# A change to a kernel

A Trainium2 kernel in raw Bass. Each change is traced through the code before it is run; then its result is given, and at the end why.

## The inputs

From the reference program:

~~~python
D_MODEL = 1024
BATCH = 1
SEQ = 256
DEPTH = 1
DEC_BATCH = 8
DEC_SEQ = 4
PAST_LEN = 2048
PAGE_SIZE = 128
MIX_WIDTH = D_MODEL
GDN_HEADS = 4
GDN_DK = 128
GDN_DV = MIX_WIDTH // 2 // GDN_HEADS
GLA_HEADS = 4
GLA_DK = 64
GLA_DV = (MIX_WIDTH - GDN_HEADS * GDN_DV) // GLA_HEADS
GLA_GATE_RANK = 16
GLA_GATE_NORMALIZER = 16.0
CONV_WIDTH = 4
CHUNK = 64
N_EXPERTS = 32
TOP_K = 4
D_FF = D_MODEL
SWIGLU_LIMIT = 7.0
SWIGLU_ALPHA = 1.702
MOE_BLOCK = 128
RMS_EPS = 1e-6
L2_EPS = 1e-6
GDN_QK_W = GDN_HEADS * GDN_DK
GDN_V_W = GDN_HEADS * GDN_DV
GDN_CONV_CH = 2 * GDN_QK_W + GDN_V_W
GLA_QK_W = GLA_HEADS * GLA_DK
GLA_V_W = GLA_HEADS * GLA_DV
IN_SPLITS = (GDN_CONV_CH, GDN_V_W, GDN_HEADS, GDN_HEADS, GLA_QK_W, GLA_QK_W, GLA_V_W, GLA_V_W, GLA_GATE_RANK)
IN_DIM = sum(IN_SPLITS)
kernel_name = "hymba_gdn_gla_moe_step"
_drawn_inputs = setup_inputs
def setup_inputs(seed: int = 0) -> dict:
    key = jax.random.key(seed)
    ks = jax.random.split(key, 24)
    f32 = jnp.float32
    L, D = DEPTH, D_MODEL
    def nrm(k, shape, scale):
        return jax.random.normal(k, shape, f32) * scale
    dt = jnp.exp(jax.random.uniform(ks[9], (L, GDN_HEADS), f32, np.log(1e-3), np.log(1e-1)))
    return {
        "x_prompt": nrm(ks[0], (BATCH, SEQ, D), 1.0),
        "x_sample": nrm(ks[1], (DEC_BATCH, DEC_SEQ, D), 1.0),
        "state_gdn_conv": nrm(ks[2], (L, DEC_BATCH, CONV_WIDTH - 1, GDN_CONV_CH), 1.0),
        "state_gdn": nrm(ks[3], (L, DEC_BATCH, GDN_HEADS, GDN_DK, GDN_DV), 0.1),
        "state_gla": nrm(ks[4], (L, DEC_BATCH, GLA_HEADS, GLA_DK, GLA_DV), 0.1),
        "rms_mix_w": 1.0 + nrm(ks[5], (L, D), 0.02),
        "w_in": nrm(ks[6], (L, D, IN_DIM), D ** -0.5),
        "conv_w": nrm(ks[7], (L, CONV_WIDTH, GDN_CONV_CH), CONV_WIDTH ** -0.5),
        "gdn_a_log": jnp.log(jax.random.uniform(ks[8], (L, GDN_HEADS), f32, 1.0, 16.0)),
        "gdn_dt_bias": dt + jnp.log(-jnp.expm1(-dt)),
        "gdn_norm_w": 1.0 + nrm(ks[10], (L, GDN_DV), 0.02),
        "gla_gk_w": nrm(ks[11], (L, GLA_GATE_RANK, GLA_QK_W), GLA_GATE_RANK ** -0.5),
        "gla_gk_b": nrm(ks[12], (L, GLA_QK_W), 0.01),
        "gla_norm_w": 1.0 + nrm(ks[13], (L, GLA_DV), 0.02),
        "w_out": nrm(ks[14], (L, MIX_WIDTH, D), MIX_WIDTH ** -0.5),
        "rms_ffn_w": 1.0 + nrm(ks[15], (L, D), 0.02),
        "w_router": nrm(ks[16], (L, D, N_EXPERTS), D ** -0.5),
        "b_router": nrm(ks[17], (L, N_EXPERTS), 0.01),
        "w_up": nrm(ks[18], (L, N_EXPERTS, D, 2 * D_FF), D ** -0.5),
        "b_up": nrm(ks[19], (L, N_EXPERTS, 2 * D_FF), 0.01),
        "w_down": nrm(ks[20], (L, N_EXPERTS, D_FF, D), D_FF ** -0.5),
        "b_down": nrm(ks[21], (L, N_EXPERTS, D), 0.01),
        "rms_final_w": 1.0 + nrm(ks[22], (D,), 0.02),
    }
def setup_inputs(seed=0):
    import zlib
    import numpy as np
    out = dict(_drawn_inputs(seed))
    spreads = {}
    factors = {'gla_gk_b': 8.0,
     'b_up': 8.0,
     'b_down': 8.0,
     'rms_final_w': 22.633,
     'gdn_norm_w': 2.668,
     'b_router': 2.724,
     'gla_norm_w': 2.707}
    for name, (base, spread) in spreads.items():
        noise = np.random.default_rng([zlib.crc32(name.encode()), seed]).standard_normal(out[name].shape)
        drawn = base * np.exp(spread * noise) if base else spread * noise
        out[name] = __import__('jax').numpy.asarray(drawn.astype(out[name].dtype))
    for name, factor in factors.items():
        out[name] = (out[name] * factor).astype(out[name].dtype)
    return out
~~~

## The kernel

This version passes the check below. Parts that the changes do not touch are left out, as marked.

~~~python
from contextlib import ExitStack
import concourse.bass as bass
from concourse import mybir
P = 128
F32 = mybir.dt.float32
I32 = mybir.dt.int32
ALU = mybir.AluOpType
ACT = mybir.ActivationFunctionType
AX_X = mybir.AxisListType.X
D = 1024
KT = D // P
SEQ, NB, NS = 256, 8, 4
SMP = NB * NS
T = SEQ + SMP
NTT = 3
TN = [P, P, SMP]
TO = [0, P, 2 * P]
H = 4
QK = 512
CH = 3 * QK
# ... lines 21 to 31 left out
def program(nc, a, o):
    ctx = ExitStack()
    with ctx:
        def sb(name, shape, dt=F32):
            return ctx.enter_context(nc.sbuf_tensor(name, shape, dt))
        def sem(name):
            return ctx.enter_context(nc.semaphore(name))
        bank = [ctx.enter_context(nc.psum_tensor(f"bank{i}", [P, 512], F32)) for i in range(8)]
        def cut(base, at, *shape):
            n = 1
            for s in shape:
                n *= s
            v = base[:, at:at + n]
            if len(shape) == 2:
                v = v.rearrange("p (a b) -> p a b", a=shape[0])
            if len(shape) == 3:
                v = v.rearrange("p (a b c) -> p a b c", a=shape[0], b=shape[1])
            return v
# ... lines 50 to 52 left out
        sgs = cut(ring, 0, NB, H, P)
        S3 = 3 * UNIT
        KQ = cut(ring, S3, 2, H, T)
# ... lines 56 to 71 left out
        kbs = [ring[:, at:at + QK] for at in (S3 + 3456, S3 + 4608, S3 + 5120)]
        crow = ring[:, S3 + 8064:S3 + 8064 + CH]
        gdiag = cut(ring, S3 + 6912, H, T)
# ... lines 75 to 83 stand in the diff
        kdg = cut(xb, 0, 3, 256)
        vg = cut(xb, 1152, 3, 512)
        ob = sb("ob", [P, 3 * D])
# ... lines 87 to 89 left out
        ot = cut(ob, 0, 3, D)
        hist = ob[0:27, 0:D]
        xeT = cut(xb, 0, KT, P)
        yr = xb[:, D:2 * D]
        gu = cut(xb, 2 * D, 2, 512)
# ... lines 95 to 106 left out
        AG = cut(convf, 0, 2 * H, P)
        AGs = cut(convf, 2 * H * P, H, SMP)
        wbc = convf[:, 0:D]
        qf = sb("qkv", [P, 3 * CH])
        qkv = cut(qf, 0, 3, CH)
        x2 = cut(qf, 0, 3, D)
        kgm = cut(qf, 3 * D, NB, P)
        vn = qkv[:, :, 0:QK]
# ... lines 115 to 122 left out
        seqm = sb("seqm", [SMP, NB])
        resets = sb("resets", [P, T])
        sgp = sb("sgp", [P, H, P])
        sls = sb("sls", [P, 2, NB, P])
        slp = sb("slp", [P, 2, P])
        bTf = sb("bT", [P, 2 * T])
        bT = cut(bTf, 0, 2, T)
        S = bTf[:, 0:T]
        lg = mlf[:, 0:96]
        m8 = sb("m8", [P, 3, 8])
        gts = mlf[:, 96:192]
        eqs = mlf[:, 192:288]
        pre = mlf[:, 288:384]
        selm = mlf[:, 384:480]
        gates = mlf[:, 480:576]
        posm = mlf[:, 576:672]
        r32 = mlf[:, 672:768]
# ... lines 140 to 147 left out
        pp = sb("pp", [P, 3, 2])
        gp2 = sb("gp2", [P, 3, 2])
        wsmf = sb("wsm", [P, KT * 80])
# ... lines 151 to 156 stand in the diff
        hist_rest = sb("hist_rest", [P, QK])
        gt = sb("gt", [P, 3, 68])
        eg = sb("eg", [P, 3, H])
        ekd = sb("ekd", [P, 3, H])
# ... lines 161 to 170 stand in the diff
        ss8 = sb("ss8", [P, 24])
        rs8 = sb("rs8", [P, 24])
        mhalf = sb("mhalf", [P, 24])
        ebl = sb("ebl", [P, 2, 10])
        names = """ld_x ld_vec ld_gate ld_cst ld_sm ld_bias ld_st ld_router w_in1 w_in2
            ident_ok masks_ok v_step ss_ok rst_in rst_ok h_ok p_vec vec_ok p_hT
            hT_ok p_cT cT_ok p_at p_proj proj_ok conv_lin conv_sig conv_ok
            cs_ok p_convt convt_ok p_gk gk_x gk_e gk_l bT_ok gate_x gate_e
            gate_l gb_ok p_gt gt_ok gt_exp p_gi di_ok dexp_ok d_ok ss8_ok
            rs8_ok qkn_ok p_qkT qkT_ok p_MA MA_ok p_y y_ok p_inv inv_ok
            p_tm p_ch ch_ok vd_ok p_smp g_abs g_exp g_lvl p_glvl p_low ag_ok
            ebl_ok zg_ok smk_ok smr_ok p_gkd kdg_ok p_gch gch_ok p_gs gsT_ok p_o0 p_gag og_ok slp_ok qs_e qs_ok sq_ok qksq_ok
            osq_ok o_ok p_oT oT_ok w_out w_out2 x_again p_x2 x2_ok xw_ok p_xnT
            xnT_ok p_lgT lgT_ok p_lg route_ok ss2_ok rs2_in xn_ok p_pos kdm_ok dec_ok p_up_s
# ... lines 185 to 204 left out
        sems = {n: sem(n) for n in names}
# ... lines 206 to 209 left out
            def tick(self, ins, name):
                ins.then_inc(sems[name], 1)
                self.n[name] = self.n.get(name, 0) + 1
            def done(self, ins, name):
                self.tick(ins, name)
                self.eng.wait_ge(sems[name], self.n[name])
# ... lines 216 to 224 left out
        def samples(ap):
            return ap.rearrange("p (b j) -> p b j", b=NB)
        @block.sync
        def _(sp):
# ... lines 229 to 234 left out
            for src, at, n in rows:
                sp.dma_start(vrow[at:at + n, :], src).then_inc(sems["ld_vec"], 16)
# ... lines 237 to 241 left out
            for u in range(7):
                if u >= 2:
                    sp.wait_ge(sems["p_proj"], 1 + 4 * (u - 1))
                dst = slot[1 + u % 2].rearrange("p (k n) -> p k n", k=KT)
                sp.dma_start(dst, w_in[:, :, units[u]:units[u] + 512]).then_inc(sems[f"w_in{1 + u % 2}"], 16)
                if u == 1:
# ... lines 248 to 251 left out
                    for h in range(H):
                        sp.dma_start(sgs[:, :, h, :], a["state_gdn"][0, :, h].rearrange("b k v -> k b v")).then_inc(sems["ld_st"], 16)
                    for h in range(H):
                        r = 64 * (h % 2)
                        sp.dma_start(sls[r:r + 64, h // 2, :, :], a["state_gla"][0, :, h].rearrange("b k v -> k b v")).then_inc(sems["ld_st"], 16)
            w_o = a["w_out"].rearrange("l (k p) n -> p (l k) n", p=P)
            for u in range(2):
                sp.wait_ge(sems["p_proj"], (25, 29)[u])
                dst = slot[2 - u].rearrange("p (k n) -> p k n", k=KT)
                sp.dma_start(dst, w_o[:, :, 512 * u:512 * (u + 1)]).then_inc(sems[("w_out", "w_out2")[u]], 16)
            sp.wait_ge(sems["p_gs"], 2)
# ... lines 263 to 281 left out
            sp.wait_ge(sems["p_proj"], 33)
            load_unit(0, 2)
            sp.wait_ge(sems["p_proj"], 37)
# ... lines 285 to 308 left out
            for t in range(NTT):
                sp.wait_ge(sems["y_fin"], t + 1)
                dst = o[0][0, P * t:P * (t + 1), :] if t < 2 else o[1].rearrange("b s d -> (b s) d")
                sp.dma_start(dst, x2[0:TN[t], t, :]).then_inc(sems["st_out"], 16)
            sp.wait_ge(sems["st_out"], 48)
        @block.gpsimd
        def _(g):
# ... lines 316 to 322 left out
            c.done(g.affine_select(out=upi[:], in_=ones[:], compare_op=ALU.is_ge, fill=0.0, base=0,
                                   pattern=[[1, P]], channel_multiplier=-1), "masks_ok")
            us = upis[:].rearrange("p (b s) -> p b s", b=NB)
            c.done(g.affine_select(out=us, in_=upi[0:SMP, 0:SMP].rearrange("p (b s) -> p b s", b=NB),
                                   compare_op=ALU.is_ge, fill=0.0, base=0, pattern=[[-NS, NB], [0, NS]],
                                   channel_multiplier=1), "masks_ok")
            c.done(g.affine_select(out=seqm[:], in_=ones[0:SMP, 0:NB], compare_op=ALU.is_ge, fill=0.0, base=0,
                                   pattern=[[-NS, NB]], channel_multiplier=1), "masks_ok")
            c.done(g.affine_select(out=seqm[:], in_=seqm[:], compare_op=ALU.is_ge, fill=0.0, base=NS - 1,
                                   pattern=[[NS, NB]], channel_multiplier=-1), "masks_ok")
            g.memset(mu[:], 0)
            c.done(g.memset(ml, 0), "masks_ok")
            for l in range(LEVELS):
                w, nb = 1 << l, P >> (l + 1)
                for m, lo, hi in ((mu, w, 2 * w), (ml, 0, w)):
                    v = m[:, l, :].rearrange("p (b r) -> p b r", b=nb)[:, :, lo:hi]
                    c.done(g.memset(v, 1), "masks_ok")
                    other = 0 if m is mu else w
                    c.done(g.affine_select(out=v, in_=v, compare_op=ALU.is_ge, fill=0.0, base=-other,
                                           pattern=[[-2 * w, nb], [0, w]], channel_multiplier=1), "masks_ok")
# ... lines 343 to 348 stand in the diff
                g.tensor_copy(d[:, :, 0:3], raw[:, :, SEQ:SEQ + 3])
                for n in range(4):
# ... lines 351 to 358 stand in the diff
                g.dma_start(dst[:, D:CH], hist_rest[at]).then_inc(sems["hist_out"], 16)
            c.done(g.tensor_tensor(tri[:], upi[:], ident[:], ALU.subtract), "tri_ok")
            c.done(g.tensor_tensor(twos[:].rearrange("p a b -> p (a b)"), ident[:, 0:2 * E_N], ident[:, 2 * E_N:P], ALU.add), "tri_ok")
            c.done(g.iota(slots_io[:], pattern=[[1, CAP]], base=0, channel_multiplier=0,
                          allow_small_or_imprecise_dtypes=True), "tri_ok")
            def seq_rows(h):
                if h < 4:
                    dst, src = kdm, qkv[0:SMP, 2, QK + h * P:QK + (h + 1) * P]
                else:
                    dst, src = kgm, kdg[0:SMP, 2, (h - 4) * P:(h - 3) * P]
                c.tick(g.tensor_tensor(dst[0:SMP], bc(src.unsqueeze(1), SMP, NB, P), bc(seqm[:].unsqueeze(2), SMP, NB, P), ALU.mult), "kdm_ok")
            g.wait_ge(sems["p_smp"], 1)
            for h in range(4):
                c.tick(g.tensor_tensor(sgs[:, :, h, :], sgs[:, :, h, :], bc(egl[:, h, 2:10].unsqueeze(2), P, NB, P), ALU.mult), "dec_ok")
            seq_rows(0)
            g.wait_ge(sems["p_gs"], 1)
            g.wait_ge(sems["ebl_ok"], 2)
            for h in range(4, 6):
                st = sls[:, h - 4]
                c.tick(g.tensor_tensor(st, st, bc(ebl[:, h - 4, 2:10].unsqueeze(2), P, NB, P), ALU.mult), "dec_ok")
# ... lines 379 to 389 left out
            g.dma_start(o[3][0, 0].rearrange("h k v -> k h v"), sgp[:]).then_inc(sems["out_done"], 16)
# ... lines 391 to 394 left out
            for at, n in ((SMP, 32), (64, 64)):
                g.memset(G[at:at + n, 2, :], 0.0)
                g.memset(ot[at:at + n, 2, :], 0.0).then_inc(sems["pad_ok"], 1)
# ... lines 398 to 403 left out
            for h in range(H):
                r = 64 * (h % 2)
                g.dma_start(o[7][0, :, h].rearrange("b k v -> k b v"), sls[r:r + 64, h // 2, :, :]).then_inc(sems["st_out2"], 16)
# ... lines 407 to 413 left out
        def _(pe):
            c = Count(pe)
            def turn(out, src, n):
# ... lines 417 to 423 stand in the diff
            keep_busy(6, 14)
            pe.wait_ge(sems["h_ok"], 3)
            for k in range(KT):
                wait(pe, "hT_ok", k - 3)
                for t in range(NTT):
                    i = turn(bank[k % 4][:, TO[t]:TO[t] + TN[t]], xt[0:TN[t], t, k * P:(k + 1) * P], TN[t])
                c.tick(i, "p_hT")
            def g_sums(t):
# ... lines 432 to 434 left out
                if t == 2:
                    pe.matmul(b[:, P:P + 8], ones[0:4, :], gdiag[0:4, :, P - 1:SEQ:P], start=True, stop=True)
                    i = pe.matmul(b[:, P + 8:P + 40], ones[0:4, :], gdiag[0:4, :, SEQ + NS - 1:T:NS], start=True, stop=True)
                c.tick(i, "p_gi")
            def rows_t(t):
                n = TN[t]
                pe.wait_ge(sems["qkn_ok"], 3 * t + 2)
                for j in range(3):
                    at = 3 * t + j
                    wait(pe, "qkT_ok", at - 3)
                    src = qkv[0:n, t, (QK, 0)[j]:(QK, 0)[j] + QK] if j < 2 else kbs[t][0:n, :]
                    for h in range(H):
                        i = turn(bank[4 + at % 4][:, h * n:(h + 1) * n], src[:, h * P:(h + 1) * P], n)
# ... lines 448 to 481 left out
            pe.wait_ge(sems["v_step"], 1)
# ... lines 483 to 487 left out
            for n in range(12):
                i = turn(bank[4][:, 24 * n:24 * n + 24], crow[0:24, n * P:(n + 1) * P], 24)
# ... lines 490 to 495 left out
            for t in range(NTT):
                i = turn(bank[7][0:TN[t], 68 * t:68 * t + 68], gb[:, TO[t]:TO[t] + TN[t]], 68)
# ... lines 498 to 507 left out
            pe.wait_ge(sems["qkT_ok"], 9)
            for t in range(NTT):
# ... lines 510 to 513 left out
                for j in range(2):
                    b = bank[(4, 5, 6, 7, 0, 1)[2 * t + j]]
                    for h in range(H):
# ... lines 517 to 543 stand in the diff
                    pe.wait_ge(sems[f"w_in{1 + u % 2}"], 16 * (u // 2 + 1))
                    pe.wait_ge(sems["proj_ok"], at)
                w = slot[1 + u % 2].rearrange("p (k n) -> p k n", k=KT)
                for k in range(4 * (x % 2), 4 * (x % 2) + 4):
                    i = pe.matmul(bank[0][:, 0:T], w[:, k, n * P:(n + 1) * P], hT[:, k, :],
                                  start=k == 0, stop=k == KT - 1)
# ... lines 550 to 556 stand in the diff
                gq, gk = (gqk[:, 0:2, :], gqk[:, 2:4, :]) if k == 0 else (gQ, gK)
                wait(pe, "g_lvl", k)
                wait(pe, "ag_ok", k)
# ... lines 560 to 566 left out
                if k < 3:
                    for r in range(2):
                        rows_ = slice(64 * r, 64 * r + 64)
                        for j in range(2):
                            i = pe.matmul(bank[1][0:SMP, (2 * j + r) * SMP:(2 * j + r + 1) * SMP], gk[rows_, j, SEQ:T],
                                          gq[rows_, j, SEQ:T], start=True, stop=True)
                        if r == 0:
                            c.done(i, "p_low")
                c.tick(i, "p_glvl")
            pe.wait_ge(sems["cs_ok"], 3)
            for at in range(6):
                wait(pe, "rows_ok", at - 1)
                for n in range(4):
                    if at < 3:
                        i = turn(bank[2 + at % 2][0:TN[at], n * P:(n + 1) * P], convT[:, n, TO[at]:TO[at] + TN[at]], P)
                    else:
                        i = turn(bank[2 + at % 2][0:27, n * P:(n + 1) * P], cs[:, 4 * (at - 3) + n, :], P)
# ... lines 584 to 613 left out
            vr = lambda t, h: qkv[0:TN[t], t, 2 * QK + h * P:2 * QK + (h + 1) * P]
            kr = lambda t, h: qkv[0:TN[t], t, QK + h * P:QK + (h + 1) * P]
            nr = lambda t, h: vn[0:TN[t], t, h * P:(h + 1) * P]
# ... lines 617 to 634 left out
            for t in range(NTT):
                for j in range(2):
                    at = (0, 256, 0)[t] + j * P
# ... lines 638 to 644 stand in the diff
            heads(bank[6], lambda h: AGt[0][:, h, :], lambda h: vgr(0, h), "p_gag")
            pe.wait_ge(sems["ch_ok"], 2)
            heads(bank[2], lambda h: KQ[:, 0, h, P:SEQ], lambda h: sgp[:, h, :], None)
            heads(bank[3], lambda h: KQ[:, 1, h, P:SEQ], lambda h: sgp[:, h, :], "p_ch")
            pe.wait_ge(sems["kdg_ok"], 3)
            gla_state(0)
# ... lines 651 to 661 stand in the diff
            pe.wait_ge(sems["slp_ok"], 1)
            for h in range(H):
                r = 64 * (h % 2)
                i = pe.matmul(bank[2 + h % 2][:, (h // 2) * P:(h // 2) * P + P], gQ[r:r + 64, h // 2, P:SEQ],
                              slp[r:r + 64, h // 2, :], start=True, stop=True)
# ... lines 667 to 675 stand in the diff
            pe.wait_ge(sems["ch_ok"], 5)
            for t in range(NTT):
                n = TN[t]
                keep_busy(1, (5, 13, 7)[t])
                pe.wait_ge(sems["o_ok"], t + 1)
                for j in range(2):
                    at = 2 * t + j
                    wait(pe, "oT_ok", at - 1)
                    for h in range(H):
                        i = turn(bank[3 + 2 * (at % 2)][:, h * n:(h + 1) * n], ot[0:n, t, (4 * j + h) * P:(4 * j + h + 1) * P], n)
                    c.tick(i, "p_oT")
            def state_update(h):
                pe.wait_ge(sems["kdm_ok"], h + 1)
                b0 = (4, 6, 4, 6, 2, 0)[h]
                if h < 4:
                    wait(pe, "st_ok", h - 1)
                for b in range(NB):
                    out_b = bank[b0 + b // 4]
                    cols = slice((b % 4) * P, (b % 4) * P + P)
                    if h < 4:
                        i = pe.matmul(out_b[:, cols], kdm[0:SMP, b, :], vn[0:SMP, 2, h * P:(h + 1) * P], start=True, stop=True)
# ... lines 697 to 746 left out
            pe.wait_ge(sems["route_ok"], 1)
# ... lines 748 to 764 left out
            def up(i, q):
                pe.wait_ge(sems["sel_ok"], i * 2 + (q + 1))
                for g in range(2):
                    rows_ = slice(64 * g, 64 * g + 64)
                    pe.matmul(bank[2 * q + g][:], sels[q][rows_].rearrange("p h c -> p (h c)"), b_gu[rows_], start=True, stop=False,
                              skip_group_check=True)
# ... lines 771 to 847 left out
        def _(v):
# ... lines 849 to 866 left out
            v.wait_ge(sems["p_vec"], 1)
# ... lines 868 to 873 left out
            c.done(v.tensor_scalar(gtmp[0:4, 0, :], sm[0:4, :], gate2[:, 1:2], None, ALU.add), "v_step")
# ... lines 875 to 882 left out
                    c.done(v.tensor_copy(samples(raw[:, n, HEAD + SEQ:RAW])[:, :, 0:HEAD], samples(old[:, n, :])), "v_step")
# ... lines 884 to 887 left out
                            c.done(v.tensor_scalar(ce[:, n, 0:CW], raw[:, n, 0:CW], w, None, ALU.mult), "v_step")
# ... lines 889 to 897 left out
                c.done(v.tensor_tensor(convT[:, :, 0:SEQ], ce[:, :, 0:SEQ], e[:, :, 0:SEQ], ALU.mult), "v_step")
# ... lines 899 to 903 left out
            def rows(u):
                for t in range(NTT):
                    at = 3 * u + t
                    v.wait_ge(sems["p_convt"], at + 1)
                    dst = qkv[0:TN[t], t, QK * u:QK * (u + 1)]
# ... lines 909 to 915 left out
            c.done(v.tensor_scalar(g0, g0, 0.0, None, ALU.max), "v_step")
            c.done(v.tensor_tensor(g0, g0, gtmp[0:4, 1, :], ALU.add), "v_step")
            c.done(v.tensor_scalar(g0, g0, gate2[:, 2:3], -1.0, ALU.mult, ALU.mult), "v_step")
            c.done(v.tensor_tensor_scan(gb[0:4, :], resets[0:4, :], g0, 0.0, ALU.mult, ALU.add), "v_step")
            be = gtmp[32:36, 0, :]
            c.done(v.tensor_scalar(be, be, 1.0, None, ALU.add), "v_step")
# ... lines 922 to 942 left out
                c.done(v.tensor_scalar(gE[:, j, :], bank[5 + j][:, 0:T], vecT[:, 56 + j:57 + j], None, ALU.add), "v_step")
# ... lines 944 to 946 left out
            c.done(v.tensor_scalar(r8[:, :, 0:4], r8[:, :, 0:4], float(P) ** -0.5, None, ALU.mult), "v_step")
            def hd(ap):
                return ap.rearrange("p (a d) -> p a d", d=P)
# ... lines 950 to 971 left out
            c.done(v.tensor_tensor(nbeg[:], gt[:, :, 32:36], eg[:], ALU.mult), "v_step")
            c.done(v.tensor_scalar(nbeg[:], nbeg[:], -1.0, None, ALU.mult), "v_step")
            v.wait_ge(sems["dexp_ok"], 4)
            v.wait_ge(sems["masks_ok"], 48)
# ... lines 976 to 992 left out
                c.done(v.tensor_copy(Tt[t], eye), "v_step")
# ... lines 994 to 998 left out
            c.done(v.tensor_scalar(gE, gE, 0.0, None, ALU.min), "v_step")
            c.done(v.tensor_tensor(gE, gE, gQ, ALU.subtract), "v_step")
            c.done(v.tensor_scalar(gE, gE, 1.0 / 16, None, ALU.mult), "v_step")
# ... lines 1002 to 1017 left out
                c.done(v.tensor_tensor(e4, b4, bc(b4[:, :, :, w - 1:w], P, 2, nb, 2 * w), ALU.subtract), "v_step")
                c.done(v.scalar_tensor_tensor(out=e, in0=e, scalar=-1.0, in1=e, op0=ALU.mult, op1=ALU.min), "g_abs")
            def decayed(l):
# ... lines 1021 to 1024 left out
                c.done(v.tensor_tensor(gK[:, :, 0:n], gqk[:, 2:4, 0:n], e, ALU.mult), "g_lvl")
            def gather(k):
                v.wait_ge(sems["p_glvl"], k + 1)
                m = mone[:] if k == 0 else mu[:, k - 1, :]
                for r in range(2):
                    dst = AG[:].rearrange("p (q r) i -> p q r i", r=2)[:, :, r, :]
                    i = v.copy_predicated(dst, bc(m.unsqueeze(1), P, 4, P), bank[6 + r][:].rearrange("p (q i) -> p q i", q=4))
# ... lines 1032 to 1035 left out
            for k, (l, t) in enumerate(INV):
# ... lines 1037 to 1049 left out
                if 3 <= k < LEVELS + 3:
                    decayed(k - 3)
                if 2 <= k < LEVELS + 2:
# ... lines 1053 to 1059 stand in the diff
                    for j in range(2):
                        bp = bT[:, j, 0:SEQ].rearrange("p (c i) -> p c i", c=2)
                        bs = bT[:, j, SEQ:T].rearrange("p (b i) -> p b i", b=NB)
                        v.tensor_tensor(gE[:, j, 0:SEQ].rearrange("p (c i) -> p c i", c=2), bc(bp[:, :, P - 1:P], P, 2, P), bp, ALU.subtract)
                        i = v.tensor_tensor(gE[:, j, SEQ:T].rearrange("p (b i) -> p b i", b=NB), bc(bs[:, :, NS - 1:NS], P, NB, NS), bs, ALU.subtract)
                    c.done(i, "g_abs")
            v.wait_ge(sems["ebl_ok"], 3)
# ... lines 1067 to 1072 stand in the diff
            c.done(v.tensor_copy(sgp[:].rearrange("p h d -> p (h d)"), bank[1][:]), "ch_ok")
            v.wait_ge(sems["p_ch"], 3)
            tmp = hd(vn[:, 1, :])
            c.done(v.tensor_tensor(tmp, hd(bank[2][:]), col(nbeg[:, 1, :], P), ALU.mult), "v_step")
            vv = qkv[:, 1, 2 * QK:3 * QK]
            c.done(v.tensor_tensor(vv, vv, vn[:, 1, :], ALU.add), "ch_ok")
            o1 = ot[:, 1, 0:QK]
            c.done(v.tensor_tensor(hd(o1), hd(bank[3][:]), col(eg[:, 1, :], P), ALU.mult), "v_step")
            v.wait_ge(sems["p_ch"], 4)
            c.done(v.tensor_copy(vn[:, 1, :], bank[0][:]), "ch_ok")
            def squares(t):
# ... lines 1084 to 1086 left out
                c.done(v.tensor_scalar(s8, s8, 1.0 / P, EPS, ALU.mult, ALU.add), "osq_ok")
            def unit_rows(t):
                n = TN[t]
                c.done(v.tensor_tensor(hd(ot[0:n, t, :]), hd(ot[0:n, t, :]), bc(r8[0:n, t, :].unsqueeze(2), n, 8, P), ALU.mult), "o_ok")
            def gated(t):
                n = TN[t]
                for j in range(2):
                    v.wait_ge(sems["p_oT"], 2 * t + j + 1)
# ... lines 1095 to 1110 stand in the diff
            c.done(v.tensor_tensor(o1, o1, bank[5][:], ALU.add), "ch_ok")
            v.wait_ge(sems["p_gch"], 2)
            v.wait_ge(sems["og_ok"], 3)
            for r in range(2):
                d = ot[:, 1, QK:D].rearrange("p (j r d) -> p j r d", j=2, r=2)[:, :, r, :]
                i = v.tensor_tensor(d, d, bank[2 + r][:, 0:256].rearrange("p (j d) -> p j d", j=2), ALU.add)
            c.done(i, "gch_ok")
            v.wait_ge(sems["rs8_ok"], 2)
# ... lines 1119 to 1127 stand in the diff
            squares(2)
            v.wait_ge(sems["rs8_ok"], 3)
            unit_rows(1)
# ... lines 1131 to 1133 left out
            for j in range(2):
                i = v.scalar_tensor_tensor(out=slp[:, j, :], in0=slp[:, j, :], scalar=ebl[:, j, 1:2], in1=bank[4][:, j * P:(j + 1) * P],
                                           op0=ALU.mult, op1=ALU.add)
# ... lines 1137 to 1139 left out
            def states(h):
                v.wait_ge(sems["p_up_s"], h + 1)
                v.wait_ge(sems["dec_ok"], h + 1)
                for k in range(2):
                    st = sgs[:, 4 * k:4 * k + 4, h, :] if h < 4 else sls[:, h - 4, 4 * k:4 * k + 4, :]
                    i = v.tensor_tensor(st, st, bank[(4, 6, 4, 6, 2, 0)[h] + k][:].rearrange("p (b d) -> p b d", b=4), ALU.add)
# ... lines 1146 to 1149 left out
            for j in range(2):
                for t in range(NTT):
# ... lines 1152 to 1157 left out
                    c.tick(v.tensor_tensor(by_rows(ot[0:TN[t], t, cols]), by_cols(d), by_cols(wbc[0:TN[t], cols]), ALU.mult), "xw_ok")
            v.wait_ge(sems["ss2_ok"], 3)
            c.done(v.tensor_scalar(rst[:], ss[:], 1.0 / D, EPS, ALU.mult, ALU.add), "rs2_in")
# ... lines 1161 to 1163 left out
            for t in range(NTT):
                n = TN[t]
                c.tick(v.tensor_scalar(ot[0:n, t, :], ot[0:n, t, :], rst[0:n, t:t + 1], None, ALU.mult), "xn_ok")
            v.memset(lg[:], 0.0)
            v.memset(r32[:], 1.0)
            c.done(v.memset(selm[:], 0.0), "v_step")
            c.done(v.memset(r32[:, 0:3 * E_N:E_N], 0.0), "v_step")
            v.wait_ge(sems["p_lg"], 1)
            for t in range(NTT):
                n = TN[t]
                c.done(v.scalar_tensor_tensor(out=lg[0:n, E_N * t:E_N * (t + 1)], in0=bank[4][0:n, E_N * t:E_N * (t + 1)],
                                              scalar=rst[0:n, t:t + 1], in1=brt[0:n], op0=ALU.mult, op1=ALU.add), "lg_ok")
# ... lines 1176 to 1179 left out
            m1, m4 = m8[:, :, 0:1], m8[:, :, 3:4]
            c.done(v.tensor_tensor(e3(gates), e3(lg), c3(m1), ALU.subtract), "lg_ok")
            c.done(v.tensor_tensor(e3(gts), e3(lg), c3(m4), ALU.is_gt), "v_step")
# ... lines 1183 to 1192 stand in the diff
            c.done(v.reciprocal(den[:], den[:]), "v_step")
            c.done(v.tensor_tensor(e3(gates), e3(gates), c3(den[:].unsqueeze(2)), ALU.mult), "gat_ok")
            c.done(v.memset(posm[:], 0.0), "v_step")
            v.wait_ge(sems["p_pos"], 1)
            for t in range(NTT):
                n = TN[t]
                cols = slice(E_N * t, E_N * (t + 1))
                c.done(v.scalar_tensor_tensor(out=posm[0:n, cols], in0=bank[5][0:n, cols], scalar=1.0, in1=selm[0:n, cols], op0=ALU.add, op1=ALU.mult), "v_step")
            c.done(v.tensor_scalar(posm[:], posm[:], -1.0, None, ALU.add), "v_step")
            def pick_gu(q, e):
                v.tensor_copy(sels[q], bc(twos[:, :, bass.ds(e, 1)], P, 2, CAP)).then_inc(sems["sel_ok"], 1)
            def swiglu(i, q):
# ... lines 1205 to 1210 left out
                v.scalar_tensor_tensor(out=gu[:, 1], in0=gu[:, 1], scalar=1.0, in1=gu[:, 0], op0=ALU.add, op1=ALU.mult).then_inc(sems["ta_ok"], 1)
# ... lines 1212 to 1215 left out
            def gain(w, ats=range(6), banks=(6, 7, 6, 7, 6, 7)):
                for at in ats:
# ... lines 1218 to 1220 left out
                    v.tensor_tensor(d, d, bank[banks[at]][0:TN[t], :], ALU.add).then_inc(sems["sc_ok"], 1)
# ... lines 1222 to 1246 left out
            c.done(v.tensor_reduce(cnt[0:1, 0:1], bank[6][0:1, 0:E_N], AX_X, ALU.max), "v_step")
            for k in range(4):
                c.done(v.tensor_scalar(cgt[0:1, k:k + 1], cnt[0:1, 0:1], float(CAP * (k + 1)), None, ALU.is_gt), "v_step")
            c.done(v.tensor_reduce(cnt[0:1, 1:2], cgt[0:1, :], AX_X, ALU.add), "v_step")
            c.done(v.tensor_scalar(cnt[0:1, 1:2], cnt[0:1, 1:2], 1.0, None, ALU.add), "v_step")
# ... lines 1252 to 1284 left out
        def _(act):
            c = Count(act)
            act.wait_ge(sems["ld_x"], 32)
            act.wait_ge(sems["v_step"], 2)
# ... lines 1289 to 1291 left out
            def land(at):
                act.wait_ge(sems["p_proj"], at + 1)
# ... lines 1294 to 1301 left out
            for u in range(3):
                raw, ce = raws[u % 2], ces[u % 2]
                wait(act, "conv_ok", u - 1)
                wait(act, "cs_ok", u - 1)
# ... lines 1306 to 1317 left out
                act.wait_ge(sems["conv_lin"], u + 1)
                act.wait_ge(sems["cs_ok"], u + 1)
# ... lines 1320 to 1330 left out
            def turned(t):
                n = TN[t]
                for j in range(3):
                    at = 3 * t + j
                    act.wait_ge(sems["p_qkT"], at + 1)
                    dst = (KQ[:, 0], KQ[:, 1], kbT)[j][:, :, TO[t]:TO[t] + n]
# ... lines 1337 to 1339 left out
            act.wait_ge(sems["cs_ok"], 3)
            for n in range(4):
# ... lines 1342 to 1348 left out
                c.tick(act.copy(convT[:, n, :], b[:, 0:T]), "proj_ok")
                if n == 1:
                    for t in range(NTT):
                        act.wait_ge(sems["di_ok"], t + 1)
                        c.tick(act.activation(Dtt[t], Dtt[t], ACT.Exp), "dexp_ok")
                    act.wait_ge(sems["di_ok"], 4)
                    c.tick(act.activation(egl[:], egl[:], ACT.Exp), "dexp_ok")
            act.wait_ge(sems["conv_ok"], 3)
            for at in range(6):
                act.wait_ge(sems["p_rows"], at + 1)
                dst = vg[0:TN[at], at, :] if at < 3 else (hist[:, 0:512], hist[:, 512:D], hist_rest[0:27, :])[at - 3]
                n = TN[at] if at < 3 else 27
                c.tick(act.copy(dst, bank[2 + at % 2][0:n, :]), "rows_ok")
            for k, (l, t) in enumerate(INV):
                n = TN[t]
                act.wait_ge(sems["p_y"], k + 1)
                c.tick(act.copy(Yt[t], bank[INV_BANKS[t][0]][0:n, 0:H * n].rearrange("p (h i) -> p h i", h=H)), "y_ok")
                for x in gate_tiles[k]:
                    act.wait_ge(sems["p_proj"], 22 + x)
                    wait(act, "zg_ok", x - 3)
                    b = bank[0]
                    act.copy(zg[:, x, :], b[:, 0:T])
                    c.tick(act.activation(ce_z[:, x % 4, :], b[:, 0:T], ACT.Sigmoid), "proj_ok")
                if 3 <= k < 3 + LEVELS:
                    n = T if k - 3 < 2 else SEQ
# ... lines 1374 to 1386 stand in the diff
                    act.copy(ebl[:, :, 0:2], bT[:, :, P - 1:SEQ:P])
                    c.done(act.copy(ebl[:, :, 2:10], bT[:, :, SEQ + NS - 1:T:NS]), "gt_exp")
                    c.done(act.activation(ebl[:], ebl[:], ACT.Exp), "ebl_ok")
                if k == 5 + LEVELS:
                    act.wait_ge(sems["g_abs"], LEVELS + 2)
                    c.tick(act.activation(gE, gE, ACT.Exp), "ebl_ok")
            act.wait_ge(sems["p_gkd"], 1)
            for t in range(NTT):
                n = TN[t]
                at = (0, 256, 0)[t]
                c.tick(act.copy(kdg[0:n, t, :], bank[(4, 4, 7)[t]][0:n, at:at + 256]), "kdg_ok")
            act.wait_ge(sems["hist_out"], 64)
            act.wait_ge(sems["p_o0"], 1)
            c.tick(act.copy(ot[:, 0, 0:QK], bank[5][:]), "og_ok")
            act.wait_ge(sems["p_gag"], 1)
            c.tick(act.copy(ot[:, 0, QK:D], bank[6][:]), "og_ok")
            act.wait_ge(sems["p_gch"], 1)
            c.tick(act.copy(slp[:].rearrange("p j d -> p (j d)"), bank[4][:, 0:256]), "slp_ok")
            act.wait_ge(sems["p_gag"], 2)
            c.tick(act.copy(ot[:, 1, QK:D], bank[7][:]), "og_ok")
            act.wait_ge(sems["og_ok"], 3)
            for t in range(NTT):
# ... lines 1409 to 1411 left out
                if t == 2:
                    act.wait_ge(sems["smr_ok"], 3)
# ... lines 1414 to 1434 left out
            def rows_in(j, b, value):
                act.wait_ge(sems["p_gat"], value)
                act.copy(xeT[:, 4 * j:4 * j + 4, :].rearrange("p a b -> p (a b)"), bank[b][:]).then_inc(sems["xe_ok"], 1)
# ... lines 1438 to 1440 left out
            def turned_act(w):
                act.wait_ge(sems["p_at"], w)
                act.copy(aT.rearrange("p a b -> p (a b)"), bank[4][:]).then_inc(sems["aT_ok"], 1)
            def rows_out(q, w):
                act.wait_ge(sems["p_yd"], w)
                for h in range(2):
                    act.copy(yr[CAP * q:CAP * (q + 1), 512 * h:512 * (h + 1)], bank[5][CAP * h:CAP * (h + 1), :]).then_inc(sems["yb_ok"], 1)
# ... lines 1448 to 1451 left out
            act.copy(S[0:E_N], bank[5][0:E_N, 0:T]).then_inc(sems["S_ok"], 1)
            act.wait_ge(sems["rnd_ok"], 1)
            rounds = act.value_load(rnd[0:1, 0:1], min_val=1, max_val=5)
            with act.Fori(0, rounds * PAIRS) as i:
# ... lines 1456 to 1458 left out
                act.copy(S, bank[6][:, 0:T]).then_inc(sems["S_ok"], 1)
# ... lines 1460 to 1491 left out
~~~

## The check

Each version is built for the chip and then run in the instruction-level simulator with its race detector on. The run must end, and the outputs must be finite and agree with the reference within bounds. A version can fail by a data race, a semaphore race, a deadlock, NaN or inf, wrong values, a read of memory that it has not written, or a refusal by the build. The simulator fills memory that was never written with NaN and refuses most reads of bytes that still belong to an earlier tile.

## Change 1, to the kernel above

~~~diff
--- before.py
+++ after.py
@@ -75,9 +75,6 @@
         kdm = cut(ring, S3 + 9216, NB, P)
         qksq = ring[:, S3 + 8 * RAW:S3 + 8 * RAW + D]
         osqs = [ring[:, at:at + D] for at in (S3 + 8064, S3 + 6912)]
-        skT = sb("skT", [P, 2, P])
-        sqT = sb("sqT", [P, 2, 64])
-        qs = sb("qs", [P, 2, SMP])
         xb = sb("xb", [P, 3 * D])
         xt = cut(xb, 0, 3, D)
         gqk = cut(xb, 0, 4, T)
@@ -151,6 +148,11 @@
         wsm = cut(wsmf, 0, KT, 80)
         wr = cut(wsmf, 0, KT, E_N)
         brt = wsmf[:, KT * E_N:KT * E_N + E_N]
+        MS = 2 * SMP + NS
+        kqmf = sb("kqm", [P, 3 * NB * MS])
+        kqm = [kqmf[:, NB * MS * h:NB * MS * (h + 1)] for h in range(3)] + [wsmf[:, 0:NB * MS]]
+        MG = SMP + NS
+        qsmf = sb("qsm", [P, NB * MG])
         sm = sb("sm", [80, T])
         gb = sb("gb", [68, T])
         gtmp = sb("gtmp", [36, 2, T])
@@ -161,10 +163,13 @@
         nbeg = sb("nbeg", [P, 3, H])
         egl = sb("egl", [P, H, 10])
         gate2 = sb("gate2", [4, 3])
-        vrow = sb("vrow", [60, P])
+        vrowf = sb("vrow", [P, P])
+        vrow = vrowf[0:60]
+        qs = cut(vrowf, 0, 2, SMP)
         vecT = sb("vecT", [P, 60])
         gkw = sb("gkw", [80, 256])
         cT = sb("cT", [P, 12, 24])
+        qsm = [qsmf[:, 0:NB * MG], cT[:].rearrange("p a b -> p (a b)")]
         cs = sb("cs", [P, 12, 27])
         ss = sb("ss", [P, 3])
         rst = sb("rst", [P, 3])
@@ -343,6 +348,10 @@
                     c.done(g.affine_select(out=v, in_=v, compare_op=ALU.is_ge, fill=0.0, base=other + w - 1,
                                            pattern=[[2 * w, nb], [0, w]], channel_multiplier=-1), "masks_ok")
             c.done(g.tensor_copy(mone[:], ident[:]), "masks_ok")
+            g.memset(kqmf[:], 0.0)
+            g.memset(qsm[0], 0.0).then_inc(sems["masks_ok"], 1)
+            g.wait_ge(sems["p_proj"], 1)
+            g.memset(kqm[3], 0.0).then_inc(sems["masks_ok"], 1)
             for u in range(3):
                 g.wait_ge(sems["proj_ok"], 1 + 4 * (u + 1))
                 d, raw = cs[:, 4 * u:4 * u + 4, :], raws[u % 2]
@@ -351,8 +360,15 @@
                     r = samples(raw[:, n, HEAD + SEQ:RAW])
                     i = g.tensor_copy(samples(d[:, n, 3:27]), r[:, :, NS:NS + HEAD])
                 c.done(i, "cs_ok")
+            g.wait_ge(sems["conv_lin"], 3)
+            g.memset(qsm[1], 0.0).then_inc(sems["masks_ok"], 1)
             g.wait_ge(sems["ss8_ok"], 1)
             c.done(g.tensor_tensor(rs8[:], ss8[:], mhalf[:], ALU.pow), "rs8_ok")
+            g.wait_ge(sems["qkT_ok"], 9)
+            g.wait_ge(sems["masks_ok"], 50)
+            for h in range(H):
+                own = kqm[h].rearrange("p (b r) -> p b r", r=MS)[:, :, 0:2 * SMP].rearrange("p b (a q) -> p b a q", a=2)[:, :, :, 0:NS]
+                g.tensor_copy(own, KQ[:, :, h, SEQ:T].rearrange("p a (b j) -> p b a j", b=NB)).then_inc(sems["cs_ok"], 1)
             g.wait_ge(sems["rows_ok"], 6)
             for dst, at in ((o[2][0, 0], slice(0, 3)), (o[5].rearrange("l b r c -> (l b r) c"), slice(3, 27))):
                 g.dma_start(dst[:, 0:D], hist[at]).then_inc(sems["hist_out"], 16)
@@ -417,7 +433,7 @@
                 return pe.transpose(out, src, ident[0:n, 0:n])
             pe.wait_ge(sems["ident_ok"], 2)
             pe.wait_ge(sems["ld_vec"], 80)
-            c.tick(turn(bank[7][:, 0:60], vrow[:], 60), "p_vec")
+            c.tick(turn(bank[7][:, 0:60], vrow, 60), "p_vec")
             def keep_busy(b, times):
                 for _ in range(times):
                     pe.matmul(bank[b][:, 0:P], ident[:], ident[:], start=True, stop=True)
@@ -517,27 +533,25 @@
                         i = pe.matmul(b[0:n, h * n:(h + 1) * n], KQ[:, 0, h, tok],
                                       (kbT[:, h, tok], KQ[:, 1, h, tok])[j], start=True, stop=True)
                     c.tick(i, "p_MA")
-            def gdn_sample(b, h0):
-                if b == 0 and h0 == 0:
+            def gdn_sample(h, b0):
+                if b0 == 0 and h == 0:
                     pe.wait_ge(sems["ld_st"], 128)
                     pe.wait_ge(sems["ag_ok"], 3)
-                for h in range(h0, h0 + 2):
-                    ov = bank[1][:, 64 * h:64 * h + 64].rearrange("p (a i) -> p a i", a=2)[:, :, NS * b:NS * (b + 1)]
-                    i = pe.matmul(ov, sgs[:, b, h, :], KQ[:, :, h, SEQ + NS * b:SEQ + NS * (b + 1)], start=True, stop=True)
-                if b == NB - 1 and h0 == 2:
+                    pe.wait_ge(sems["cs_ok"], 7)
+                for b in range(b0, b0 + 2):
+                    i = pe.matmul(bank[1][0:2 * SMP, h * P:(h + 1) * P], kqm[h][:, 2 * SMP * b:2 * SMP * (b + 1)], sgs[:, b, h, :],
+                                  start=b == 0, stop=b == NB - 1)
+                if b0 == NB - 2 and h == H - 1:
                     c.tick(i, "p_smp")
-            def gla_sample(r, b):
-                if b == 0 and r == 0:
+            def gla_sample(j, b):
+                if b == 0 and j == 0:
                     pe.wait_ge(sems["qs_ok"], 1)
-                    pe.wait_ge(sems["smk_ok"], 1)
-                if b == 0 and r == 1:
-                    pe.wait_ge(sems["p_low"], 4)
-                for j in range(2):
-                    at = 64 * r + 32 * j + NS * b
-                    i = pe.matmul(bank[1][:, at:at + NS], sls[64 * r:64 * r + 64, j, b, :],
-                                  qs[64 * r:64 * r + 64, j, NS * b:NS * (b + 1)], start=True, stop=True)
-                if b == NB - 1:
-                    c.tick(i, "p_low" if r == 0 else "p_gs")
+                    pe.wait_ge(sems["smk_ok"], 2)
+                for r in range(2):
+                    i = pe.matmul(bank[1][SMP * r:SMP * (r + 1), j * P:(j + 1) * P], qsm[j][64 * r:64 * r + 64, SMP * b:SMP * (b + 1)],
+                                  sls[64 * r:64 * r + 64, j, b, :], start=b == 0, stop=b == NB - 1, skip_group_check=True)
+                if b == NB - 1 and j == 1:
+                    c.tick(i, "p_gs")
             def gate_half(x):
                 u, n, at = 5 + x // 8, x // 2 % 4, 21 + x // 2
                 if x % 2 == 0:
@@ -550,7 +564,7 @@
                     if k == KT - 1:
                         c.tick(i, "p_proj")
                     if 6 <= x < 10:
-                        gdn_sample(2 * (x - 6) + k % 4 // 2, 2 * (k % 2))
+                        gdn_sample(x - 6, 2 * (k % 4))
                     if 10 <= x < 14:
                         gla_sample((x - 10) // 2, 4 * (x % 2) + k % 4)
             def gla_level(k):
@@ -638,7 +652,7 @@
                     i = turn(bank[(4, 4, 7)[t]][0:TN[t], at:at + P], gK[:, j, TO[t]:TO[t] + TN[t]], P)
             c.tick(i, "p_gkd")
             pe.wait_ge(sems["ch_ok"], 1)
-            pe.wait_ge(sems["gsT_ok"], 1)
+            pe.wait_ge(sems["gsT_ok"], 2)
             heads(bank[1], lambda h: kr(0, h), lambda h: nr(0, h), "p_ch")
             heads(bank[5], lambda h: Att[0][:, h, :], lambda h: nr(0, h), "p_o0")
             pe.wait_ge(sems["rows_ok"], 6)
@@ -651,11 +665,7 @@
             heads(bank[7], lambda h: AGt[1][:, h, :], lambda h: vgr(1, h), "p_gag")
             pe.wait_ge(sems["ch_ok"], 3)
             heads(bank[0], lambda h: Ut[1][:, h, :], lambda h: vr(1, h), "p_ch")
-            for j in range(2):
-                pe.wait_ge(sems["og_ok"], 2 + j)
-                for h in range(H):
-                    i = turn(bank[6 + j][0:SMP, h * P:(h + 1) * P], skT[:].rearrange("p a b -> p (a b)")[:, 64 * h + 32 * j:64 * h + 32 * j + 32], P)
-            c.tick(i, "p_smp")
+            pe.wait_ge(sems["og_ok"], 1)
             pe.wait_ge(sems["ch_ok"], 4)
             heads(bank[1], lambda h: kr(1, h), lambda h: nr(1, h), "p_ch")
             heads(bank[5], lambda h: Att[1][:, h, :], lambda h: nr(1, h), "p_ch")
@@ -667,9 +677,8 @@
             c.tick(i, "p_gch")
             gla_state(1)
             pe.wait_ge(sems["smr_ok"], 1)
+            pe.wait_ge(sems["og_ok"], 2)
             heads(bank[6], lambda h: Ut[2][:, h, :], lambda h: vr(2, h), "p_smp", SMP)
-            for h in range(H):
-                i = turn(bank[7][0:SMP, h * P:(h + 1) * P], sqT[:, h % 2, 32 * (h // 2):32 * (h // 2) + 32], P)
             heads(bank[0], lambda h: AGt[2][:, h, :], lambda h: vgr(2, h), "p_gs", SMP)
             pe.wait_ge(sems["smr_ok"], 2)
             heads(bank[6], lambda h: Att[2][:, h, :], lambda h: nr(2, h), "p_smp", SMP)
@@ -1053,7 +1062,11 @@
                     level(k - 2)
                 if k == 5:
                     v.wait_ge(sems["qs_e"], 1)
-                    c.tick(v.tensor_tensor(qs[:], qs[:], gqk[:, 0:2, SEQ:T], ALU.mult), "qs_ok")
+                    v.wait_ge(sems["masks_ok"], 51)
+                    for j in range(2):
+                        own = qsm[j].rearrange("p (b r) -> p b r", r=MG)[:, :, 0:NS]
+                        i = v.tensor_tensor(own, samples(qs[:, j, :]), samples(gqk[:, j, SEQ:T]), ALU.mult)
+                    c.tick(i, "qs_ok")
                 if k == 4 + LEVELS:
                     v.wait_ge(sems["ebl_ok"], 2)
                     c.done(v.tensor_tensor(gQ, gqk[:, 0:2, :], gE, ALU.mult), "g_abs")
@@ -1067,6 +1080,12 @@
             c.done(v.tensor_tensor(gK, gqk[:, 2:4, :], gE, ALU.mult), "g_lvl")
             def col(ap, n):
                 return bc(ap.unsqueeze(2), n, H, P)
+            os_ = ot[0:SMP, 2, 0:QK]
+            vs = qkv[0:SMP, 2, 2 * QK:3 * QK]
+            v.wait_ge(sems["smk_ok"], 2)
+            c.done(v.tensor_tensor(hd(vn[0:SMP, 2, :]), hd(vn[0:SMP, 2, :]), col(nbeg[0:SMP, 2, :], SMP), ALU.mult), "v_step")
+            c.done(v.tensor_tensor(hd(os_), sgp[0:SMP], col(eg[0:SMP, 2, :], SMP), ALU.mult), "v_step")
+            c.done(v.tensor_tensor(vs, vs, vn[0:SMP, 2, :], ALU.add), "smr_ok")
             v.wait_ge(sems["p_ch"], 1)
             c.done(v.tensor_copy(vn[:, 0, :], bank[0][:]), "ch_ok")
             v.wait_ge(sems["p_ch"], 2)
@@ -1095,16 +1114,10 @@
                     z = zg[:, 4 * j:4 * j + 4, TO[t]:TO[t] + n]
                     c.done(v.scalar_tensor_tensor(out=z, in0=bank[3 + 2 * j][:, 0:4 * n].rearrange("p (h i) -> p h i", h=H), scalar=vecT[:, 58 + j:59 + j],
                                                   in1=z, op0=ALU.mult, op1=ALU.mult), "oT_ok")
-            v.wait_ge(sems["p_smp"], 2)
-            os_ = ot[0:SMP, 2, 0:QK]
-            vs = qkv[0:SMP, 2, 2 * QK:3 * QK]
-            c.done(v.tensor_tensor(hd(vn[0:SMP, 2, :]), hd(bank[6][0:SMP, :]), col(nbeg[0:SMP, 2, :], SMP), ALU.mult), "v_step")
-            v.tensor_tensor(hd(os_), hd(bank[7][0:SMP, :]), col(eg[0:SMP, 2, :], SMP), ALU.mult)
-            c.done(v.tensor_tensor(vs, vs, vn[0:SMP, 2, :], ALU.add), "smr_ok")
             v.wait_ge(sems["p_ch"], 5)
             c.done(v.tensor_tensor(sgp[:], sgp[:], bc(egl[:, :, 1:2], P, H, P), ALU.mult), "v_step")
             c.done(v.tensor_tensor(sgp[:].rearrange("p h d -> p (h d)"), sgp[:].rearrange("p h d -> p (h d)"), bank[1][:], ALU.add), "ch_ok")
-            v.wait_ge(sems["p_smp"], 3)
+            v.wait_ge(sems["p_smp"], 2)
             c.done(v.tensor_copy(vn[0:SMP, 2, :], bank[6][0:SMP, :]), "smr_ok")
             squares(0)
             v.wait_ge(sems["p_ch"], 6)
@@ -1119,9 +1132,9 @@
             unit_rows(0)
             v.wait_ge(sems["p_gs"], 2)
             og = ot[0:SMP, 2, QK:D]
-            c.done(v.tensor_copy(og, bank[7][0:SMP, :]), "v_step")
+            v.wait_ge(sems["gsT_ok"], 2)
             c.done(v.tensor_tensor(og, og, bank[0][0:SMP, :], ALU.add), "v_step")
-            v.wait_ge(sems["p_smp"], 4)
+            v.wait_ge(sems["p_smp"], 3)
             c.done(v.tensor_tensor(os_, os_, bank[6][0:SMP, :], ALU.add), "smr_ok")
             squares(1)
             gated(0)
@@ -1183,10 +1196,10 @@
             c.done(v.tensor_tensor(e3(eqs), e3(lg), c3(m4), ALU.is_equal), "v_step")
             c.done(v.tensor_reduce(ndd[:], e3(gts), AX_X, ALU.add), "v_step")
             c.done(v.tensor_scalar(ndd[:], ndd[:], -1.0, float(TOPK), ALU.mult, ALU.add), "v_step")
-            c.done(v.tensor_tensor_scan(pre[:], r32[:], eqs[:], 0.0, ALU.mult, ALU.add), "v_step")
+            c.done(v.tensor_tensor_scan(pre[:], r32[:], eqs, 0.0, ALU.mult, ALU.add), "v_step")
             c.done(v.tensor_tensor(e3(pre), e3(pre), c3(ndd[:].unsqueeze(2)), ALU.is_le), "v_step")
-            c.done(v.tensor_tensor(eqs[:], eqs[:], pre[:], ALU.mult), "v_step")
-            c.done(v.tensor_tensor(selm[:], gts[:], eqs[:], ALU.add), "route_ok")
+            c.done(v.tensor_tensor(eqs, eqs, pre[:], ALU.mult), "v_step")
+            c.done(v.tensor_tensor(selm[:], gts[:], eqs, ALU.add), "route_ok")
             v.wait_ge(sems["gexp_ok"], 1)
             c.done(v.tensor_tensor(gates[:], gates[:], selm[:], ALU.mult), "v_step")
             c.done(v.tensor_reduce(den[:], e3(gates), AX_X, ALU.add), "v_step")
@@ -1374,13 +1387,16 @@
                     act.wait_ge(sems["g_abs"], k - 2)
                     c.tick(act.activation(gE[:, :, 0:n], gE[:, :, 0:n], ACT.Exp), "g_exp")
                 if k == 4:
-                    c.tick(act.activation(qs[:], bT[:, :, SEQ:T], ACT.Exp), "qs_e")
+                    c.tick(act.activation(qs, bT[:, :, SEQ:T], ACT.Exp), "qs_e")
                 if k == 9:
                     act.wait_ge(sems["p_smp"], 1)
-                    c.tick(act.copy(skT[:].rearrange("p a b -> p (a b)"), bank[1][:, 0:256]), "smk_ok")
+                    c.tick(act.copy(vn[0:SMP, 2, :], bank[1][0:SMP, :]), "smk_ok")
+                    c.tick(act.copy(sgp[0:SMP].rearrange("p h d -> p (h d)"), bank[1][SMP:2 * SMP, :]), "smk_ok")
                 if k == 11:
                     act.wait_ge(sems["p_gs"], 1)
-                    c.tick(act.copy(sqT[:].rearrange("p a b -> p (a b)"), bank[1][:, 0:128]), "gsT_ok")
+                    for r in range(2):
+                        dst = ot[0:SMP, 2, QK:D].rearrange("p (j r d) -> p j r d", j=2, r=2)[:, :, r, :]
+                        c.tick(act.copy(dst, bank[1][SMP * r:SMP * (r + 1), 0:2 * P].rearrange("p (j d) -> p j d", j=2)), "gsT_ok")
                 if k == 3 + LEVELS:
                     act.wait_ge(sems["g_lvl"], LEVELS)
                     c.tick(act.activation(gE, bT, ACT.Exp), "ebl_ok")
~~~

### Trace

1. The hunks in order.
 - `skT`, `sqT` and the `qs` tensor go.
 - `kqmf` [P, 1632] and `qsmf` [P, 288] arrive. `kqm[3]` lies over `wsmf`, `qs` over `vrowf`, and `qsm[1]` over `cT`.
 - GpSimd gains memsets (`masks_ok` 49 to 51) and four copies (`cs_ok` 4 to 7).
 - `gdn_sample` and `gla_sample` swap operands and accumulate in bank 1.
 - PE waits change (`gsT_ok` 2, `og_ok` 1 and 2), and two transpose groups go.
 - Vector writes `qsm`, moves the `os_`/`vs` block up and renumbers `p_smp`.
 - `eqs[:]` becomes `eqs`.
 - ScalarE copies bank 1 to `vn`, `sgp` and `ot`.

2. Layout of `kqm`. MS = 68, so a head holds 544 columns: 3 × 544 = 1632, and `wsmf` has 640. The copy puts (a, q) of batch b at 68b + 32a + q. The matmul window starts at 64b, so the row is 4b + 32a + q.
 - b = 0 gives rows 0–3 and 32–35. b = 3 gives 12–15 and 44–47. b = 7 gives 28–31 and 60–63.
 - Could a neighbour enter the window? Batch b−1 lands at 4b − 68 + 32a + q, at most −5 for b = 7. Batch b+1 lands at 68 + 4b or above, past 63. Each window has only its own columns, and zeros elsewhere.

3. Layout of `qsm`. MG = 36, so 288 columns, the same as `cT`'s 12 × 24. The value sits at 36b + q and the window at 32b, so the row is 4b + q. Batch b−1 lands at 4b − 36 + q, at most −5; batch b+1 at 36 + 4b. Clean for b = 0, 4 and 7.

4. Do the zeros precede the values?
 - Printed `masks_ok` ticks: upi 1, upis 1, seqm 2, ml 1, then 7 levels × 2 × 3 = 42, mone 1. That is 48, equal to Vector's wait.
 - `qsm[0]` makes 49, `kqm[3]` 50, `qsm[1]` 51, all from one engine. `kqmf`'s memset has no increment of its own, but it stands before the `qsm[0]` memset in a strict FIFO, and each core serves the same partitions in both.
 - The copies follow `g.wait_ge(sems["masks_ok"], 50)`, and Vector's writes follow 51. Ordered.

5. Are the borrowed bytes free?
 - `wsmf`: the memset waits `p_proj` 1. The constants `1 + 4 * (u - 1)` and `1 + 4 * (u + 1)` show one projection beyond the groups of four, consistent with the small one coming first. The projection itself is left out.
 - The router load that later refills `wsmf` is also left out; its place is not guessed.
 - `cT`: the memset waits `conv_lin` 3. Vector copies the history `old` with `done` in each unit, and ScalarE's wait of u+1 shows one `conv_lin` per unit.
 - `vrowf`: the transpose giving `p_vec` stands early on PE; ScalarE writes `qs` at k = 4 after `p_y` 5, later on that queue.

6. Does GpSimd block itself? It now waits `conv_lin` 3 and `qkT_ok` 9 before `rows_ok` 6. `rs8_ok`, which the normalised rows need, still comes before the second wait. On PE the `qkT_ok` 9 wait stands above the `p_rows` loop, so the new wait is met before the old one. PE's `cs_ok` 7 comes at x = 6, and the four copies need only `qkT_ok` and `masks_ok`. No cycle. Older `cs_ok` waits stop at 3, which the first three increments alone satisfy.

7. `gdn_sample` runs with h = x − 6 and b0 = 2(k % 4). Tile x = 6 walks k 0–3 and tile 7 walks k 4–7, but x % 2 selects a half, so each x has four k values: b0 = 0, 2, 4, 6. Thus h = 0 covers b 0–7, start at 0 and stop at 7. The tick falls at b0 = 6, h = 3.
 - Bank 0's gate accumulation is interleaved, but in another bank.
 - Head 1's start clears bank 1's bits only after head 0 has stopped; data stay. The `ag_ok` 3 wait guards the earlier use of bank 1.

8. `gla_sample` has j = (x − 10) // 2 and b = 4(x % 2) + k % 4, so b 0–7 for each j; the tick is at j = 1, b = 7. The old `p_low` wait between row halves is gone. Can two row tiles collide?
 - r = 0 uses rows 0–63 and writes partitions 0–31; r = 1 uses rows 64–127 and writes 32–63. The Trainium skill's PSUM page measures the collision per bank × quadrant, and zero regions per quadrant. However, it also quotes the vendor's tiling guide, which forbids different row tiles in the same bank without that exception. The measured rule clears this access; it remains the riskiest one.
 - The interleaved groups lie in different quadrants, so one start does not clear the other's bits. j = 1 starts after j = 0 has stopped. `skip_group_check=True` covers the group check.

9. Values. `KQ[:, 0]` holds k (source offset QK) and `KQ[:, 1]` holds q. Rows 0–31 go to `vn` and meet `nbeg`; rows 32–63 go to `sgp` and meet `eg`. For GLA, partition block r and column block j go to head 2j + r, as in the printed layout of prompt rows. Same products as before.

10. Destinations.
 - `vn[0:SMP, 2, :]` overlies q rows whose transposes precede `p_smp` on PE.
 - `sgp` is rewritten by Vector only after its own `done` on the `os_` product.
 - `ot[0:SMP, 2, QK:D]` is now written earlier, by ScalarE at k = 11. `hist` covers only columns 0–1023 of `ob`, while tile 2 begins at 2048. Other views of `ob` may be in left-out lines; no conflict is printed.
 - ScalarE moving partitions 32–63 to 0–31 is of the same kind as `rows_out`.

11. Bank reuse.
 - Bank 1: PE waits `gsT_ok` 2, both halves; `gla_sample` waits `smk_ok` 2.
 - Bank 5: `og_ok` 1 follows ScalarE's read. Bank 6: `og_ok` 2 follows its read.
 - Bank 7: its transposes are gone, and the next printed user is `state_update`, behind `o_ok`, which Vector reaches after `og_ok` 3.
 - Banks 2 and 3 keep `ch_ok` 4.

12. Counts. `p_smp` is now 1 sample, 2 Ut, 3 Att; Vector waits 2 and 3. `smr_ok` still gives 1, 2, 3, with the first tick moved up. `p_low` stops at 3 and its printed wait for 4 is gone. `og` is read after `gsT_ok` 2.

13. Space grows by 6528 + 1152 − 1024 − 512 − 256 = 5888 bytes per partition. The total cannot be formed.

14. Forecast: no printed line gives a fault. The riskiest new access is the pair of row tiles in bank 1; the split of outputs at partition 32 closes it. The left-out aliases of `ob`, the router load and the space total hold the remaining doubt. A pass is expected.

Verdict before the run: it passes the check (chance of passing: 75 in 100).

### Result

The version passed the check. It also gave the right result on a Trainium2 chip.

## Why change 1 passed

A near version failed with a data race:

~~~text
PsumBankConflict: PSUM bank conflict (core 0): PE WRITE(bank5) and the earlier Activation READ(bank5) both use PSUM bank 5, partitions 0-31, and nothing orders them: the earlier instruction is Activation instruction #140 and engine PE is only synchronized with Activation instructions through #139.
Prior Instruction I-3262 : ACT TensorCopy wait:S[p_o0]>=1 out=[dt.float32@ob_set:[[3072, 128], [1, 512]]] in=[dt.float32@bank5_set:[[512, 128], [1, 512]]]  update:S[og_ok]++1
[cut]
~~~

From that version to this one:

~~~diff
--- before.py
+++ after.py
@@ -666,4 +666,5 @@
             pe.wait_ge(sems["ch_ok"], 3)
             heads(bank[0], lambda h: Ut[1][:, h, :], lambda h: vr(1, h), "p_ch")
+            pe.wait_ge(sems["og_ok"], 1)
             pe.wait_ge(sems["ch_ok"], 4)
             heads(bank[1], lambda h: kr(1, h), lambda h: nr(1, h), "p_ch")
~~~

The easiest place to break was bank 5. PE writes it with `heads(bank[5], lambda h: Att[0][:, h, :], lambda h: nr(0, h), "p_o0")`. ScalarE reads it in `act.copy(ot[:, 0, 0:QK], bank[5][:])`, which ticks `og_ok` to 1, and PE then writes it again with `Att[1]`.

Before the change, the deleted transpose loop protected that read: it waited `og_ok` 2 and then 3 ahead of the second write. With the loop gone, the next `og_ok` wait on PE, `pe.wait_ge(sems["og_ok"], 2)`, stands after that write. `ch_ok` 4 does not stand in for it, because Vector's first printed `og_ok` wait comes later. `gsT_ok` and `kdg_ok` are ticked by ScalarE before this copy. The copy can also be late, since it waits `hist_out` 64.

The added `pe.wait_ge(sems["og_ok"], 1)` is the only line by which the near version differs. Its message names the pair: PE's write of bank 5 against Activation #140, the copy that updates `og_ok`, with PE synchronized only through #139. The rule that nothing may leave such a pair unordered comes from the message. The Trainium skill's PSUM page says the same for two engines on one bank and quadrant, and reports an error and wrong data on the chip. The near version was not run on a chip.

The trace in hindsight. Step 11 decided it, with "Bank 5: og_ok 1 follows ScalarE's read". It does not mention that the deleted loop's `og_ok` 2 and 3 had done this work, and step 14 ranked the bank 1 row tiles above it. Recounted and right: 48 `masks_ok` ticks, window edges at −5, 5888 bytes of growth, `p_smp` up to 3.

Step 5 on the projection order and the router load, step 10 on other views of `ob`, and step 13 on the space total rested on left-out lines. The pass settles that this build fits and that the check finds no conflict in those aliases. The separate chip run gave the right result with the bank 1 row tiles.

To carry over. When a change deletes PE work together with its semaphore waits, check each later PE write to a PSUM bank that another engine reads, and find which remaining wait on PE covers that read.
